# A change to a kernel

A Trainium2 kernel in raw Bass. Each change is traced through the code before it is run; then its result is given, and at the end why.

## The inputs

From the reference program:

~~~python
D_MODEL = 1024
BATCH = 1
SEQ = 512
DEPTH = 1
N_MIXERS = 2
EPS = 1e-6
DSW_PATTERNS = ((128, 1), (512, 4), (2048, 16))
DSW_GROUPS = len(DSW_PATTERNS)
DSW_HEADS = 16
DSW_HEAD_DIM = D_MODEL // DSW_HEADS
DSW_IN_DIM = 3 * DSW_GROUPS * DSW_HEADS * DSW_HEAD_DIM
GLA_HEADS = 4
GLA_DK = D_MODEL // 2
GLA_DV = D_MODEL
GLA_HK = GLA_DK // GLA_HEADS
GLA_HV = GLA_DV // GLA_HEADS
GLA_GATE_RANK = 16
GLA_TAU = 16.0
GLA_CHUNK = 64
GLA_SPLITS = (GLA_DK, 2 * GLA_DK, 2 * GLA_DK + GLA_DV, 2 * GLA_DK + GLA_DV + GLA_GATE_RANK)
GLA_IN_DIM = 2 * GLA_DK + 2 * GLA_DV + GLA_GATE_RANK
FFN_DIM = 2816
CONV_WIDTH = 3
N_ATTN_LAYERS = (DEPTH + 1) // N_MIXERS
N_GLA_LAYERS = DEPTH // N_MIXERS
kernel_name = "hybrid_dilated_attn_gla_convffn_adaln"
_drawn_inputs = setup_inputs
def setup_inputs(seed: int = 0) -> dict:
    key = jax.random.key(seed)
    ks = jax.random.split(key, 20)
    D, F = D_MODEL, FFN_DIM
    def nrm(k, shape, scale):
        return jax.random.normal(k, shape, jnp.float32) * scale
    return {
        "x": nrm(ks[0], (BATCH, SEQ, D), 1.0),
        "c": nrm(ks[1], (BATCH, D), 1.0),
        "w_ada": nrm(ks[2], (DEPTH, D, 6 * D), 0.5 * D ** -0.5),
        "b_ada": nrm(ks[3], (DEPTH, 6 * D), 0.01),
        "norm_mix": 1.0 + nrm(ks[4], (DEPTH, D), 0.01),
        "norm_ffn": 1.0 + nrm(ks[5], (DEPTH, D), 0.01),
        "attn_w_in": nrm(ks[6], (N_ATTN_LAYERS, D, DSW_IN_DIM), D ** -0.5),
        "attn_w_out": nrm(ks[7], (N_ATTN_LAYERS, D, D), D ** -0.5),
        "gla_w_in": nrm(ks[8], (N_GLA_LAYERS, D, GLA_IN_DIM), D ** -0.5),
        "gla_w_gate": nrm(ks[9], (N_GLA_LAYERS, GLA_GATE_RANK, GLA_DK), GLA_GATE_RANK ** -0.5),
        "gla_b_gate": nrm(ks[10], (N_GLA_LAYERS, GLA_DK), 0.01),
        "gla_norm": 1.0 + nrm(ks[11], (N_GLA_LAYERS, GLA_HV), 0.01),
        "gla_w_out": nrm(ks[12], (N_GLA_LAYERS, GLA_DV, D), GLA_DV ** -0.5),
        "ffn_w_up": nrm(ks[13], (DEPTH, D, 2 * F), D ** -0.5),
        "ffn_conv_w": nrm(ks[14], (DEPTH, CONV_WIDTH, F), CONV_WIDTH ** -0.5),
        "ffn_conv_b": nrm(ks[15], (DEPTH, F), 0.01),
        "ffn_w_down": nrm(ks[16], (DEPTH, F, D), F ** -0.5),
        "norm_final": 1.0 + nrm(ks[17], (D,), 0.01),
    }
def setup_inputs(seed=0):
    import zlib
    import numpy as np
    out = dict(_drawn_inputs(seed))
    spreads = {}
    factors = {'b_ada': 6.331, 'norm_mix': 8.0, 'norm_ffn': 8.0, 'ffn_conv_b': 8.0, 'norm_final': 5.746}
    for name, (base, spread) in spreads.items():
        noise = np.random.default_rng([zlib.crc32(name.encode()), seed]).standard_normal(out[name].shape)
        drawn = base * np.exp(spread * noise) if base else spread * noise
        out[name] = __import__('jax').numpy.asarray(drawn.astype(out[name].dtype))
    for name, factor in factors.items():
        out[name] = (out[name] * factor).astype(out[name].dtype)
    return out
~~~

## The kernel

This version passes the check below. Parts that the changes do not touch are left out, as marked.

~~~python
from contextlib import ExitStack
import concourse.bass as bass
from concourse import mybir
F32 = mybir.dt.float32
F32R = mybir.dt.float32r
ACT = mybir.ActivationFunctionType
ALU = mybir.AluOpType
AX = mybir.AxisListType
P = 128
T = 512
D = 1024
KT = D // P
NT = T // P
H, E = 16, 64
PAIRS = H // 2
GROUPS = 3
FF = 2816
FT = FF // P
HALF = T // 2
QUAD = 32
EPS = 1e-6
SCORE_SCALE = float(E) ** -0.5
MASKED = -3.0e38
ROOT_STEPS = 6
MIX_STEPS = 8
STRIPS = 3 * GROUPS
RING = 3
QKV_STRIPS = PAIRS * STRIPS
OUT_STRIPS = KT
FRAW, FRING = 2, 4
UP_STRIPS = 2 * FT
PT_RING = 4
MOD = 6 * KT
MIDDLE = (2, 6)
MOD1 = 2 * KT
ADA1 = ((0, 2), (2, 4), (4, 6), (6, 8))
ROWS_A = MOD + 2 * KT
ROWS_B = 4 * FT
def strip_of(s):
    if s < GROUPS:
        return "v", s
    return "qk"[(s - GROUPS) % 2], (s - GROUPS) // 2
def in_order(group, which, src, dst):
    if which == "v" or (group == 0 and which == "k"):
        return src, dst
    if group == 0:
        return (src.rearrange("p (b j r) -> p b j r", b=NT, r=4),
                dst.rearrange("p (b r j) -> p b j r", b=NT, r=4))
    return src.rearrange("p (j r) -> p j r", r=4), dst.rearrange("p (r j) -> p j r", r=4)
def decoder_layer(nc, x, c, w_ada, b_ada, norm_mix, norm_ffn, attn_w_in, attn_w_out,
# ... lines 51 to 60 left out
    with ctx:
        def tensor(scope, name, shape, dt=F32):
            return scope.enter_context(nc.sbuf_tensor(name, shape, dt))
        def sem(name):
            return ctx.enter_context(nc.semaphore(name))
# ... lines 66 to 68 left out
        wl = tensor(ctx, "wl", [P, FRING, KT, P], F32R)
# ... lines 70 to 75 left out
        mod = tensor(ctx, "mod", [P, MOD])
# ... lines 77 to 117 left out
        xn2 = tensor(scope_f, "xn2", [P, 4, HALF])
        xs2 = tensor(scope_f, "xs2", [P, 2, HALF])
        fh = tensor(scope_f, "fh", [P, KT, T], F32R)
        fl = tensor(scope_f, "fl", [P, KT, T], F32R)
# ... lines 122 to 135 left out
        banks = [ctx.enter_context(nc.psum_tensor(f"bank{i}", [P, T], F32)) for i in range(8)]
# ... lines 137 to 151 left out
        low_done = [sem("low_done0"), sem("low_done1")]
# ... lines 153 to 156 left out
        hh_done, hl_done = sem("hh_done"), sem("hl_done")
# ... lines 158 to 173 left out
        fh_ready, fl_ready, fstrip_done = sem("fh_ready"), sem("fl_ready"), sem("fstrip_done")
# ... lines 175 to 182 left out
        def turns_before(n):
            return 0 if isinstance(n, int) and n == 0 else 6 * n - 4
        SCORE_AT = {0: 0, 2: 1, 4: 2, 6: 3}
        TURN_V_AT = {3: 0, 5: 1, 7: 2}
        ADA_READ_AT = {0: 0, 1: 1, 2: 2, 3: 3, 5: 4, 6: 5, 7: 6, 8: 7}
        ADA_AT = 10
        TURN_P_AT = {12: 0, 14: 1, 15: 2, 16: 3}
        PV_AT = {14: 0, 15: 1, 16: 2, 17: 3}
        HALVES = 2 * STRIPS
        TURN_V_FIRST = {6: 0, 7: 1, 8: 2}
        ADA_READ_FIRST = {4: 0, 5: 1, 6: 2, 7: 3, 12: 4, 13: 5, 14: 6, 15: 7}
        ADA_FIRST = 17
        FILL_AT = {1: 3, 3: 3, 5: 3, 7: 10, 12: 3, 14: 1, 15: 1, 17: 4}
        OUT_AHEAD = 4
# ... lines 197 to 200 left out
        def start_bank(c):
            return banks[(5, 6, 7, 4)[c]]
        BACK_AT = {4: (0,), 5: (1,), 6: (2, 3), 7: (4, 5, 6, 7)}
        def out_part(t, m):
            return t[:, m % 4, T * (m // 4):T * (m // 4 + 1)]
        def outer_before(t):
            return t if t < MIDDLE[1] else t - (MIDDLE[1] - MIDDLE[0])
        def low_of(t):
            if MIDDLE[0] <= t < MIDDLE[1]:
                return middle_low, t - MIDDLE[0] + 1
            return hl_done, outer_before(t) + 1
        def y_bank(o):
            return banks[(o + 4) % 8]
        def is_first(n):
            return isinstance(n, int) and n == 0
        def is_last(n):
            return isinstance(n, int) and n == PAIRS - 1
        def qkv_bank(n, par, s):
            return banks[s] if is_first(n) and s in (2, 3) else proj[(par + s) % 2]
        def qkv_slot(n, s):
            return RING if is_first(n) and s == RING else s % RING
        def split_at(n, h):
            if h % 2:
                return None
            if is_first(n) and h < 8:
                return h // 2 + 3 if h < 6 else None
            return h // 2 + 2
        def out_slot(o):
            return {2: 3, 3: 2}.get(o, o % FRING)
        def ada1_slice(c, t):
            if c < 2:
                return ada1[:, c, t]
            return (x_nat, xr_nat)[c - 2][:, t // 2, D // 2 * (t % 2):D // 2 * (t % 2 + 1)]
        def of_tiles(t, lo, hi):
            return t[:, 0:MOD1].rearrange("p (g t) -> p g t", g=2)[:, :, lo:hi]
        def columns(eng, at, n):
            return slice(at, at + n) if isinstance(at, int) else bass.ds(at, n)
        def bodies(eng, body):
            body(0, 0, True, False)
            with eng.Fori(0, (PAIRS - 2) // 2) as m:
                body(2 * m + 1, 1, True, True)
                body(2 * m + 2, 0, True, True)
            body(PAIRS - 1, 1, True, True)
            body(PAIRS, 0, False, True)
        def p_blocks(j):
            tiles = (2 * (j % 2), 2 * (j % 2) + 1)
            return [(b, part) for b in tiles for part in range(2) if not (j == 0 and b == 0 and part == 0)]
        def tile_of(t, f):
            at = slice(f, f + 1) if isinstance(f, int) else bass.ds(f, 1)
            return t[:, at].rearrange("p a n -> p (a n)")
        def tap(k, f):
            return cols_b[:, FT * k + f:FT * k + f + 1] if isinstance(f, int) else cols_b[:, bass.ds(FT * k + f, 1)]
        def split_slot(split, j, u, value, ready, dst):
            slot = u % FRING
            if dst is wh:
                if isinstance(j, int) and j < FRING:
                    free = (tail_done, FRING + j + 1)
                else:
                    free = (fstrip_done, j - FRING + 1)
                split(fraw_in[u % FRAW], value, raw[:, u % FRAW], wh[:, slot], free, ready)
            else:
                split(fh_ready, j + 1, raw[:, u % FRAW], wh[:, slot], wl[:, slot], ready)
        def split_ffn(split, i, u, ready, dst):
            split_slot(split, 4 * i + u + 3, (u + 3) % FRING, 16 * (2 * i + (u + 3) // 2 + 1), ready, dst)
        def split_down(split, k, u, pair, ready, dst):
            split_slot(split, UP_STRIPS + k + 3, (u + 3) % FRING, 16 * (UP_STRIPS // 2 + pair + 2 + u % 2), ready, dst)
        def split_out(split, o, ready, dst):
            g = QKV_STRIPS + o
            if dst is wh:
                last = {2: None, 3: QKV_STRIPS, 6: QKV_STRIPS + 4, 7: QKV_STRIPS + 3}.get(o, g - FRING + 1)
                split(raw_in[g % RING], 16 * (g // RING + 1), raw[:, g % RING], wh[:, out_slot(o)],
                      last and (strip_done, last), ready)
            else:
                split(h_ready, g + 1, raw[:, g % RING], wh[:, out_slot(o)], wl[:, out_slot(o)], ready)
        def split_first(split, j, ready, dst):
            if dst is wh:
                split(fraw_in[j], 16, raw[:, j], wh_first[:, j], (strip_done, QKV_STRIPS + OUT_AHEAD), ready)
            else:
                split(fh_ready, j + 1, raw[:, j], wh_first[:, j], wl_first[:, j], ready)
        def downs(eng, down):
            down(0, 0, 0)
            down(1, 1, 0)
            with eng.Fori(0, (FT - 6) // 4) as m:
                for u in range(4):
                    down(4 * m + 2 + u, (2 + u) % FRING, 2 * m + 1 + u // 2)
            for k in range(FT - 4, FT):
                down(k, k % FRING, k // 2)
        @block.sync
        def _(sp):
# ... lines 290 to 293 left out
            def load_ada1(c):
                lo, hi = ADA1[c]
                for t in range(KT):
                    if c == 2:
                        sp.wait_ge(xr_done, 2)
                        sp.wait_ge(pool_xr_done, 2)
                        sp.wait_ge(start_turned, KT)
                    if c == 3:
                        sp.wait_ge(start_turned, 2 * KT + 1)
                    sp.dma_start(ada1_slice(c, t).rearrange("p (g n) -> p g n", g=2), ada1_src[:, t, :, P * lo:P * hi]
                                 ).then_inc(ada1_in[4 * c + t // 2], 16)
            def load_first(s):
                sp.dma_start(raw[:, s], w_qkv[:, :, 2 * GROUPS * D + s * D:2 * GROUPS * D + s * D + P]
                             ).then_inc(raw_in[s], 16)
# ... lines 308 to 342 left out
            def up_columns(f, u):
                return w_up[:, :, columns(sp, FF * u + P * f, P)]
# ... lines 345 to 348 left out
            with sp.Fori(1, FT) as f:
                for u in range(2):
                    src = up_columns(f, u)
                    sp.wait_ge(fh_ready, 2 * f + u - FRAW + 1)
                    sp.wait_ge(fl_ready, 2 * f + u - FRAW + 1)
                    sp.dma_start(raw[:, u], src).then_inc(fraw_in[u], 16)
            with sp.Fori(0, FT // 2) as m:
                for u in range(2):
                    j = UP_STRIPS + 2 * m + u
                    src = w_down[columns(sp, 2 * m + u, 1)].rearrange("a p n -> p (a n)")
                    sp.wait_ge(fh_ready, j - FRAW + 1)
                    sp.wait_ge(fl_ready, j - FRAW + 1)
                    sp.dma_start(raw[:, u].rearrange("p t n -> p (t n)"), src).then_inc(fraw_in[u], 16)
            sp.wait_ge(act_l_done, FT)
# ... lines 363 to 370 left out
        def _(pool):
# ... lines 372 to 410 left out
            for hf in range(2):
                for t in range(0, KT, 2):
                    tokens = slice(HALF * hf, HALF * (hf + 1))
                    pool.wait_ge(shifted, (KT * hf + t) // 2 + 1)
                    nc.gpsimd.tensor_tensor(fl[:, t, tokens], xs2[:, t // 2 % 2], fh[:, t, tokens].bitcast(F32),
                                            ALU.subtract).then_inc(low_done[0], 1)
            pool.wait_ge(gained, 2)
            pool.wait_ge(rstd_step, 3)
# ... lines 419 to 423 left out
        def _(pe):
# ... lines 425 to 444 left out
            def start_modulation(c):
                lo, hi = ADA1[c]
                if c == 1:
                    pe.wait_ge(pool_acc1_step, KT - 1)
                else:
                    pe.wait_ge(acc1_step, KT * max(c, 1))
                for i in range(2 * (hi - lo)):
                    at = P * (2 * lo + i)
                    last = nc.tensor.transpose(start_bank(c)[:, P * i:P * (i + 1)], acc1[:, at:at + P],
                                               ident[:])
                last.then_inc(mod1_done, 1)
# ... lines 456 to 476 left out
            def half_strip(bank, slot, half, xh, xl):
                for t in range(half * KT // 2, (half + 1) * KT // 2):
                    nc.tensor.matmul(bank[:], wl[:, slot, t], xh[:, t], start=(t == 0), stop=False)
                    nc.tensor.matmul(bank[:], wh[:, slot, t], xh[:, t], start=False, stop=False)
                    last = nc.tensor.matmul(bank[:], wh[:, slot, t], xl[:, t], start=False, stop=(t == KT - 1))
                return last
# ... lines 483 to 504 left out
            def turn_values(n, par, g):
                k, use = g % 2, g // 2
                pe.wait_ge(strip_taken, STRIPS * n + g + 1)
                if not (isinstance(n, int) and n == 0 and use == 0):
                    pe.wait_ge(turn_taken[k], turns_before(n) + use)
                src = v_t[:, (par + g) % 2]
                for b in range(NT):
                    keys = src[:, P * b:P * (b + 1)] if g == 0 else src[:, b:T:4]
                    last = nc.tensor.transpose(turn[k][:, P * b:P * (b + 1)], keys, ident[:])
                last.then_inc(turned[k], 1)
            def sum_ada(n):
                pe.wait_ge(acc_step, KT * (n + 1))
                pe.wait_ge(turn_taken[1], turns_before(n) + 1)
                for j in range(NT):
                    last = nc.tensor.transpose(turn[1][:, P * j:P * (j + 1)], acc[:, P * j:P * (j + 1)], ident[:])
                last.then_inc(turned[1], 1)
            def turn_probs(n, u, before):
                hd, j, k = u % 2, u // 2, u % 2
                pe.wait_ge(scaled, 8 * (n - 1) + u + 1)
                pe.wait_ge(turn_taken[k], turns_before(n) + before + j)
                for i, (b, part) in enumerate(p_blocks(j)):
                    last = nc.tensor.transpose(turn[k][:, P * i:P * (i + 1)],
                                               probs[:, hd, j // 2, b, P * part:P * (part + 1)], ident[:])
                last.then_inc(turned[k], 1)
            def weigh_values(n, par, u, before):
# ... lines 530 to 545 left out
                last.then_inc(pv_done, 1)
            def out_tiles(o, tiles, tokens=slice(0, T)):
                bank, slot = out_banks[o % 4], out_slot(o)
                for t in tiles:
                    nc.tensor.matmul(bank[:, tokens], wl[:, slot, t], oh[:, t, tokens], start=(t == 0), stop=False)
                    nc.tensor.matmul(bank[:, tokens], wh[:, slot, t], oh[:, t, tokens], start=False, stop=False)
                    last = nc.tensor.matmul(bank[:, tokens], wh[:, slot, t], ol[:, t, tokens], start=False,
                                            stop=(t == KT - 1))
                return last
            def sum_squares(hf):
                pe.wait_ge(sq_added, OUT_STRIPS - 1 + (OUT_STRIPS - OUT_AHEAD) * hf)
                for i in (2 * hf, 2 * hf + 1):
                    last = nc.tensor.matmul(squares[:, i:i + 1], sq_sum[:, P * i:P * (i + 1)], ones[:, 0:1],
                                            start=True, stop=True)
                last.then_inc(sq_summed, 1)
            def spread_root(hf):
                pe.wait_ge(diag_done, 2 * (hf + 1))
                nc.tensor.matmul(o_acc[hf][:, 0:HALF], ones[:], diag[:, HALF * hf:HALF * (hf + 1)],
                                 start=True, stop=True).then_inc(spread_done, 1)
            def begin_out(steps):
                for o, t in steps:
                    if t == 0:
                        pe.wait_ge(l_ready, QKV_STRIPS + o + 1)
                        if o < 2:
                            pe.wait_ge(strip_taken, QKV_STRIPS - 1 + o)
                        else:
                            pe.wait_ge(masked, 4 * PAIRS + 1)
                    if o == 0:
                        pe.wait_ge(ol_done, t + 1)
                    out_tiles(o, (t,))
# ... lines 576 to 598 left out
                            for u in (2 * PV_AT[h], 2 * PV_AT[h] + 1):
                                weigh_values(n, 1 - par, u, before)
                        if h in TURN_P_AT:
                            for u in (2 * TURN_P_AT[h], 2 * TURN_P_AT[h] + 1):
                                turn_probs(n, u, before)
                    if attend and not project and h in FILL_AT:
                        begin_out(fill_steps[filled:filled + FILL_AT[h]])
                        filled += FILL_AT[h]
            bodies(pe, body)
            pe.wait_ge(ol_done, PAIRS)
            for o in range(OUT_AHEAD):
                out_tiles(o, (KT - 1,)).then_inc(strip_done, 1)
            for hf in range(2):
                tokens = slice(HALF * hf, HALF * (hf + 1))
                for o in range(OUT_AHEAD, OUT_STRIPS):
                    if hf == 0:
                        pe.wait_ge(l_ready, QKV_STRIPS + o + 1)
                    pe.wait_ge(x1_done, o - OUT_AHEAD + 1 if hf == 0 else o + 1)
                    out_tiles(o, range(KT), tokens).then_inc(tail_done, 1)
                    if hf == 1 and o == OUT_AHEAD:
                        sum_squares(0)
                    if hf == 1 and o == OUT_AHEAD + 1:
                        spread_root(0)
            pe.wait_ge(fl_ready, 2)
            for hf in range(2):
                tokens = slice(HALF * hf, HALF * (hf + 1))
                for t in range(KT):
                    if hf == 0 and t == 2:
                        sum_squares(1)
                    if hf == 0 and t == 6:
                        spread_root(1)
                    pe.wait_ge(low_done[t % 2], (KT * hf + t) // 2 + 1)
                    for j in range(2):
                        nc.tensor.matmul(banks[j][:, tokens], wl_first[:, j, t], fh[:, t, tokens], start=(t == 0), stop=False)
                        nc.tensor.matmul(banks[j][:, tokens], wh_first[:, j, t], fh[:, t, tokens], start=False, stop=False)
                        last = nc.tensor.matmul(banks[j][:, tokens], wh_first[:, j, t], fl[:, t, tokens],
                                                start=False, stop=(t == KT - 1))
                        if hf == 1 and t == KT - 1:
                            last.then_inc(fstrip_done, 1)
            def up(i):
                for w in range(2):
                    for u in range(2):
                        j = 4 * i + 2 * w + u
                        f = 2 * i + w
                        if isinstance(j, int) and j < 2:
                            continue
                        pe.wait_ge(fl_ready, j + 1)
                        if u == 0 and not (isinstance(i, int) and i == 0):
                            pe.wait_ge(gated, f - 1)
                        bank, slot = banks[2 * w + u], 2 * w + u
                        for t in range(KT):
                            nc.tensor.matmul(bank[:], wl[:, slot, t], fh[:, t], start=(t == 0), stop=False)
                            nc.tensor.matmul(bank[:], wh[:, slot, t], fh[:, t], start=False, stop=False)
                            last = nc.tensor.matmul(bank[:], wh[:, slot, t], fl[:, t], start=False, stop=(t == KT - 1))
                        last.then_inc(fstrip_done, 1)
            up(0)
            with pe.Fori(1, FT // 2) as i:
                up(i)
            def down(k, u, pair):
# ... lines 658 to 660 left out
                slot = u
                pe.wait_ge(fl_ready, UP_STRIPS + k + 1)
                pe.wait_ge(act_l_done, k + 1)
                for o in range(KT):
                    if static and k == 0 and o in (4, 6):
                        pe.wait_ge(gated, FT - 1 + (o == 6))
                    start = static and k == 0
                    at = slice(k, k + 1) if static else bass.ds(k, 1)
                    xh = act_h[:, at].rearrange("p a n -> p (a n)")
                    xl = act_l[:, at].rearrange("p a n -> p (a n)")
                    y = y_bank(o)
                    nc.tensor.matmul(y[:], wl[:, slot, o], xh, start=start, stop=False)
                    nc.tensor.matmul(y[:], wh[:, slot, o], xh, start=False, stop=False)
                    last = nc.tensor.matmul(y[:], wh[:, slot, o], xl, start=False, stop=False)
                last.then_inc(fstrip_done, 1)
            downs(pe, down)
            pe.wait_ge(fl_ready, UP_STRIPS + FT)
            pe.wait_ge(act_l_done, FT)
            for o in range(KT):
                for k in (FT - 2, FT - 1):
                    slot = k % FRING
                    nc.tensor.matmul(y_bank(o)[:], wl[:, slot, o], act_h[:, k], start=False, stop=False)
                    nc.tensor.matmul(y_bank(o)[:], wh[:, slot, o], act_h[:, k], start=False, stop=False)
                    last = nc.tensor.matmul(y_bank(o)[:], wh[:, slot, o], act_l[:, k], start=False, stop=(k == FT - 1))
# ... lines 685 to 692 left out
        def _(act):
# ... lines 694 to 705 left out
            nc.scalar.activation(warm[:, 2:3], ones[:, 0:1], ACT.Sqrt)
            def root_of(q, lo, hi):
                act.wait_ge(norm_step, 1 if q == 0 else ROOT_STEPS + 2 * q - 1)
                nc.scalar.activation(root[:, 2, lo:hi], root[:, 1, lo:hi], ACT.Sqrt).then_inc(root_done, 1)
            root_of(0, 0, NT)
            for t in range(KT):
# ... lines 712 to 719 left out
            def split_h(sem_in, value, src, dst, free, done):
                act.wait_ge(sem_in, value)
                if free is not None:
                    act.wait_ge(*free)
                nc.scalar.activation(dst, src, ACT.Copy).then_inc(done, 1)
            def split_qkv(n, s):
                g = STRIPS * n + s
                free = None if isinstance(g, int) and g <= RING else (strip_done, g - RING + 1)
                slot = qkv_slot(n, s)
                split_h(raw_in[s % RING], 16 * (GROUPS * n + s // RING + 1), raw[:, s % RING], wh[:, slot],
                        free, h_ready)
            def weigh_ada1(t):
                act.wait_ge(ada1_in[4 + t // 2], 32)
                for k in (t, t + 1):
                    nc.scalar.activation(ada1_slice(1, k), ada1_slice(1, k), ACT.Copy, scale=cond[:, 4, k:k + 1]
                                         ).then_inc(weighted, 1)
            def start_high(c):
                act.wait_ge(mod_step, 2 * (c + 1))
                for t in range(*ADA1[c]):
                    nc.scalar.activation(hh[:, t], xr[:, t], ACT.Identity, bias=mod[:, t:t + 1],
                                         scale=gain[:, 0, t:t + 1]).then_inc(hh_done, 1)
                    if t in range(*MIDDLE):
                        act.wait_ge(*low_of(t - 2))
                        nc.scalar.activation(xn[:, t % 2], xr[:, t], ACT.Identity, bias=mod[:, t:t + 1],
                                             scale=gain[:, 0, t:t + 1]).then_inc(middle_xn, 1)
# ... lines 745 to 754 left out
            def take_turn(n, use, dst):
                act.wait_ge(turned[1], turns_before(n) + use + 1)
                nc.scalar.activation(dst, turn[1][:], ACT.Copy).then_inc(turn_taken[1], 1)
            def body(n, par, project, attend):
                before = 2 if project else 0
                for h in range(HALVES):
# ... lines 761 to 776 left out
                    if attend:
                        if h in SCORE_AT:
# ... lines 779 to 781 left out
                            for b in (2 * (d % 2), 2 * (d % 2) + 1):
                                for hd in range(2):
                                    tile = probs[:, hd, side, b, (P if d == 0 and b == 0 else 0):HALF]
                                    last = nc.scalar.activation(tile, tile, ACT.Exp, bias=nmax[:, side, b, hd:hd + 1],
                                                                scale=SCORE_SCALE, accum_out=stat[:, side, b, 1, hd:hd + 1])
# ... lines 787 to 805 left out
            def square(e):
                o, tokens = X1_STEPS[e]
                act.wait_ge(x1_done, e + 1)
                if e >= 3:
                    act.wait_ge(sq_added, e - 2)
                nc.scalar.activation(sq2[:, e % 2, tokens] if e else sq_sum[:], xT[:, o, tokens], ACT.Square
                                     ).then_inc(sq_done, 1)
            def high_part(hf, t):
                tokens = slice(HALF * hf, HALF * (hf + 1))
                n = KT * hf + t
                act.wait_ge(xn_done, outer_before(KT) + n + 1)
                shift = mod[:, 3 * KT + t:3 * KT + t + 1]
                nc.scalar.activation(fh[:, t, tokens], xn2[:, t % 4], ACT.Identity, bias=shift).then_inc(hh_done, 1)
                if t % 2 == 0:
                    if n >= 4:
                        act.wait_ge(low_done[0], (n - 4) // 2 + 1)
                    nc.scalar.activation(xs2[:, t // 2 % 2], xn2[:, t % 4], ACT.Identity, bias=shift).then_inc(shifted, 1)
            for o in range(OUT_AHEAD):
                split_out(split_h, OUT_AHEAD + o, h_ready, wh)
                square(o)
            for e in range(4, 8):
                square(e)
                if e == 5:
                    split_first(split_h, 0, fh_ready, wh)
            root_of(1, NT, NT + 2)
            split_first(split_h, 1, fh_ready, wh)
            square(8)
            square(9)
            for t in range(3):
                high_part(0, t)
            square(10)
            high_part(0, 3)
            split_slot(split_h, 2, 2, 32, fh_ready, wh)
            square(11)
            high_part(0, 4)
            root_of(2, NT + 2, 2 * NT)
            for t in range(5, KT):
                high_part(0, t)
            for t in range(KT):
                high_part(1, t)
            def gate_branch(f):
                act.wait_ge(tap0_done, f + 1)
                if not (isinstance(f, int) and f == 0):
                    act.wait_ge(act_l_done, f)
                nc.scalar.activation(gate[:], gate_in[:], ACT.Silu).then_inc(gate_done, 1)
                act.wait_ge(gated, f + 1)
                nc.scalar.activation(tile_of(act_h, f), gate[:], ACT.Copy).then_inc(act_h_done, 1)
            def up(i):
                for w in range(2):
                    f = 2 * i + w
                    for u in range(2):
                        j = 4 * i + 2 * w + u
                        split_ffn(split_h, i, 2 * w + u, fh_ready, wh)
                        if u == 0 and not (isinstance(f, int) and f == 0):
                            gate_branch(f - 1)
                        if u == 1:
                            act.wait_ge(fstrip_done, j)
                            nc.scalar.activation(gate_in[:], banks[2 * w][:], ACT.Identity, bias=tap(3, f),
                                                 scale=tap(2, f)).then_inc(tap2_done, 1)
            up(0)
            with act.Fori(1, FT // 2) as i:
                up(i)
            gate_branch(FT - 1)
            def down(k, u, pair):
                if not (isinstance(k, int) and k >= FT - 3):
                    split_down(split_h, k, u, pair, fh_ready, wh)
            downs(act, down)
            nc.scalar.activation(warm[:, 1:2], ones[:, 0:1], ACT.Sqrt)
            for m in range(2 * NT):
# ... lines 875 to 877 left out
                if m in (5, 7):
                    pair = (m - 5) // 2
                    act.wait_ge(rstd_step, 2 + 3 * pair)
                    lo = 2 * NT + 2 * pair
                    nc.scalar.activation(root[:, 2, lo:lo + 2], root[:, 1, lo:lo + 2], ACT.Sqrt).then_inc(root_o_done, 1)
            for i in (2, 3):
                act.wait_ge(gained, NT)
# ... lines 885 to 888 left out
        def _(dve):
            dve.wait_ge(cond_step, 1)
            nc.vector.tensor_scalar(cond[:, 2], cond[:, 1], 1.0, None, ALU.add).then_inc(cond_step, 1)
            dve.wait_ge(cond_step, 2)
            nc.vector.reciprocal(cond[:, 3], cond[:, 2]).then_inc(cond_step, 1)
# ... lines 894 to 896 left out
            def accumulate(c):
                lo, hi = ADA1[c]
                part = acc1[:, 2 * P * lo:2 * P * hi]
                for t in range(KT):
                    if t % 2 == 0:
# ... lines 902 to 905 left out
                    else:
                        dve.wait_ge(acc1_step, KT * max(c - 1, 0) + t)
                        nc.vector.scalar_tensor_tensor(part, ada1_slice(c, t), cond[:, 4, t:t + 1], part,
                                                       ALU.mult, ALU.add).then_inc(acc1_step, 1)
            def add_square(e):
                tokens = X1_STEPS[e][1]
                dve.wait_ge(sq_done, e + 1)
                if e >= 2:
                    dve.wait_ge(sq_added, e - 1)
                nc.vector.tensor_tensor(sq_sum[:, tokens], sq_sum[:, tokens], sq2[:, e % 2, tokens], ALU.add
                                        ).then_inc(sq_added, 1)
            def first_root():
                v, y = root[:, 1, 0:NT], root[:, 3, 0:NT]
                nc.vector.tensor_scalar(v, root[:, 0, 0:NT], 1.0 / D, EPS, ALU.mult, ALU.add).then_inc(norm_step, 1)
                dve.wait_ge(root_done, 1)
                nc.vector.reciprocal(y, root[:, 2, 0:NT]).then_inc(norm_step, 1)
# ... lines 922 to 933 left out
            for i in range(2):
                nc.vector.tensor_scalar(xr_nat[:, i], x_nat[:, i], root[:, ROOT_STEPS, i:i + 1], None, ALU.mult
                                        ).then_inc(xr_done, 1)
            def split_l(ready, value, src, high, dst, done):
                dve.wait_ge(ready, value)
                nc.vector.tensor_tensor(dst, src, high.bitcast(F32), ALU.subtract).then_inc(done, 1)
            def split_qkv(n, s):
                split_l(h_ready, STRIPS * n + s + 1, raw[:, s % RING], wh[:, qkv_slot(n, s)],
                        wl[:, qkv_slot(n, s)], l_ready)
            dve.sem_inc(masked, 1)
            dve.sem_inc(o_summed, 1)
            def start_gains(c):
# ... lines 946 to 955 left out
                nc.vector.scalar_tensor_tensor(gain[:, 0, lo:hi], mod[:, KT + lo:KT + hi], 1.0,
                                               cols_a[:, MOD + lo:MOD + hi], ALU.add, ALU.mult).then_inc(mod_step, 1)
                dve.wait_ge(mod_step, 2 * (c + 1))
            def start_tiles(c):
                for t in range(*ADA1[c]):
                    dve.wait_ge(start_taken, KT + 2 + t + 1)
                    if t >= 2:
                        dve.wait_ge(*low_of(t - 2))
                    nc.vector.tensor_scalar(xn[:, t % 2], xr[:, t], gain[:, 0, t:t + 1], mod[:, t:t + 1],
                                            ALU.mult, ALU.add).then_inc(xn_done, 1)
                    dve.wait_ge(xn_done, outer_before(t) + 1)
                    dve.wait_ge(hh_done, t + 1)
                    nc.vector.tensor_tensor(hl[:, t], xn[:, t % 2], hh[:, t].bitcast(F32), ALU.subtract
                                            ).then_inc(hl_done, 1)
# ... lines 970 to 975 left out
            dve.wait_ge(const_done, 16)
            nc.vector.tensor_scalar(other[:], banks[7][:, 0:P], 1.0, -MASKED, ALU.subtract, ALU.mult).then_inc(same_done, 1)
            dve.wait_ge(same_done, 2)
            nc.vector.tensor_tensor(mask[:, 1, P:HALF], mask[:, 1, P:HALF], other[:], ALU.min).then_inc(same_done, 1)
            dve.wait_ge(same_done, 3)
            split_qkv(0, 2)
# ... lines 982 to 987 left out
            def take_turn(n, use, dst):
                dve.wait_ge(turned[0], turns_before(n) + use + 1)
                nc.vector.tensor_copy(dst, turn[0][:]).then_inc(turn_taken[0], 1)
# ... lines 991 to 1005 left out
            def weigh(units):
                for u in units:
                    hd, j = u % 2, u // 2
                    side = j // 2
                    for b in (2 * (j % 2), 2 * (j % 2) + 1):
                        tile = probs[:, hd, side, b, (P if j == 0 and b == 0 else 0):HALF]
                        last = nc.vector.tensor_scalar(tile, tile, mix[:, 5, side, b, hd:hd + 1], None, ALU.mult)
                    last.then_inc(scaled, 1)
            def body(n, par, project, attend):
                before = 2 if project else 0
                for h in range(HALVES):
# ... lines 1017 to 1041 left out
                    if attend:
                        if h in SCORE_AT:
                            mask_scores(n, SCORE_AT[h])
                        if h == 8:
# ... lines 1046 to 1054 left out
                            dve.wait_ge(mix_dve, MIX_STEPS * (n - 1) + 1)
                            nc.vector.tensor_tensor(mix[:, 1], stat[:, :, :, 0], mix[:, 0], ALU.subtract).then_inc(mix_dve, 1)
                            nc.vector.tensor_tensor(mix[:, 2], swap[:, ::-1, :, 0], mix[:, 0],
                                                    ALU.subtract).then_inc(mix_dve, 1)
                        if h == 9:
                            dve.wait_ge(mix_act, n)
                            nc.vector.tensor_tensor(mix[:, 5], stat[:, :, :, 1], mix[:, 3], ALU.mult).then_inc(mix_dve, 1)
                            nc.vector.tensor_tensor(mix[:, 6], swap[:, ::-1, :, 1], mix[:, 4], ALU.mult).then_inc(mix_dve, 1)
                            dve.wait_ge(mix_dve, MIX_STEPS * (n - 1) + 5)
                            nc.vector.tensor_tensor(mix[:, 7], mix[:, 5], mix[:, 6], ALU.add).then_inc(mix_dve, 1)
                            dve.wait_ge(mix_dve, MIX_STEPS * (n - 1) + 6)
                            nc.vector.reciprocal(mix[:, 8], mix[:, 7]).then_inc(mix_dve, 1)
# ... lines 1067 to 1075 left out
                    if is_last(n) and h == HALVES - 2:
                        split_out(split_l, 2, l_ready, wl)
                    if attend and not project and h == 0:
                        split_out(split_l, 3, l_ready, wl)
                if attend:
                    dve.wait_ge(oa_copied, n)
                    nat = "p (b j r) -> p b j r"
                    nc.vector.tensor_tensor(o_sum[:].rearrange(nat, b=NT, r=4), o_a[:].rearrange(nat, b=NT, r=4),
                                            o_acc[1][:].rearrange("p (r b j) -> p b j r", b=NT, r=4),
                                            ALU.add).then_inc(o_summed, 1)
                    dve.wait_ge(oh_done, n)
                    at = bass.ds(n - 1, 1)
                    nc.vector.tensor_tensor(ol[:, at].rearrange("p a n -> p (a n)"), o_sum[:],
                                            oh[:, at].rearrange("p a n -> p (a n)").bitcast(F32),
                                            ALU.subtract).then_inc(ol_done, 1)
            bodies(dve, body)
            dve.wait_ge(turn_taken[1], turns_before(PAIRS - 1) + 2)
            nc.vector.tensor_tensor(mod[:, MOD1:MOD], mod_raw[:, MOD1:MOD], cols_a[:, MOD1:MOD], ALU.add
                                    ).then_inc(mod_step, 1)
            dve.wait_ge(mod_step, 2 * len(ADA1) + 1)
            nc.vector.scalar_tensor_tensor(gain[:, 1], mod[:, 4 * KT:5 * KT], 1.0, cols_a[:, MOD + KT:MOD + 2 * KT],
                                           ALU.add, ALU.mult).then_inc(mod_step, 1)
            dve.wait_ge(mod_step, 2 * len(ADA1) + 2)
            def add_attention(e):
                o, tokens = X1_STEPS[e]
                if e < OUT_AHEAD:
                    dve.wait_ge(strip_done, QKV_STRIPS + o + 1)
                else:
                    dve.wait_ge(tail_done, e - OUT_AHEAD + 1)
                nc.vector.scalar_tensor_tensor(xT[:, o, tokens], out_banks[o % 4][:, tokens],
                                               mod[:, 2 * KT + o:2 * KT + o + 1], xT[:, o, tokens],
                                               ALU.mult, ALU.add).then_inc(x1_done, 1)
                if e not in (0, 1, 8):
                    add_square(e - 1)
            def second_root(hf):
                lo = NT + 2 * hf
                dve.wait_ge(sq_summed, hf + 1)
                nc.vector.tensor_scalar(root[:, 1, lo:lo + 2], squares[:, 2 * hf:2 * hf + 2], 1.0 / D, EPS,
                                        ALU.mult, ALU.add).then_inc(norm_step, 1)
                dve.wait_ge(root_done, 2 + hf)
                nc.vector.reciprocal(root[:, ROOT_STEPS, lo:lo + 2], root[:, 2, lo:lo + 2]).then_inc(norm_step, 1)
                dve.wait_ge(norm_step, ROOT_STEPS + 2 * (hf + 1))
                for i in (2 * hf, 2 * hf + 1):
                    nc.vector.tensor_scalar(diag[:, P * i:P * (i + 1)], ident[:], root[:, ROOT_STEPS, NT + i:NT + i + 1],
                                            None, ALU.mult).then_inc(diag_done, 1)
            def second_norm(hf, t):
                tokens = slice(HALF * hf, HALF * (hf + 1))
                if t == 0:
                    dve.wait_ge(spread_done, hf + 1)
                n = KT * hf + t
                if n >= 4:
                    dve.wait_ge(low_done[1] if t % 2 else shifted, (n - 4) // 2 + 1)
                nc.vector.scalar_tensor_tensor(xn2[:, t % 4], xT[:, t, tokens], gain[:, 1, t:t + 1],
                                               o_acc[hf][:, 0:HALF], ALU.mult, ALU.mult).then_inc(xn_done, 1)
                if t in (2, 4, 6, 7):
                    odd = t - 1 if t < 7 else 7
                    dve.wait_ge(hh_done, KT * (hf + 1) + odd + 1)
                    nc.vector.scalar_tensor_tensor(fl[:, odd, tokens], xn2[:, odd % 4], mod[:, 3 * KT + odd:3 * KT + odd + 1],
                                                   fh[:, odd, tokens].bitcast(F32), ALU.add, ALU.subtract
                                                   ).then_inc(low_done[1], 1)
            for o in range(OUT_AHEAD):
                add_attention(o)
                split_out(split_l, OUT_AHEAD + o, l_ready, wl)
            for e in range(4, 8):
                add_attention(e)
                if e == 5:
                    split_first(split_l, 0, fl_ready, wl)
            add_square(7)
            second_root(0)
            split_first(split_l, 1, fl_ready, wl)
            add_attention(8)
            add_attention(9)
            for t in range(3):
                second_norm(0, t)
            add_attention(10)
            second_norm(0, 3)
            split_slot(split_l, 2, 2, 32, fl_ready, wl)
            add_attention(11)
            add_square(11)
            second_norm(0, 4)
            second_root(1)
            for t in range(5, KT):
                second_norm(0, t)
            for t in range(KT):
                second_norm(1, t)
            def gate_branch(f, w):
                dve.wait_ge(gate_done, f + 1)
                dve.wait_ge(fstrip_done, 2 * f + 2)
                nc.vector.tensor_tensor(gate[:], gate[:], banks[2 * w + 1][:], ALU.mult).then_inc(gated, 1)
                dve.wait_ge(act_h_done, f + 1)
                nc.vector.tensor_tensor(tile_of(act_l, f), gate[:], tile_of(act_h, f).bitcast(F32),
                                        ALU.subtract).then_inc(act_l_done, 1)
            def up(i):
                for w in range(2):
                    f = 2 * i + w
                    for u in range(2):
                        split_ffn(split_l, i, 2 * w + u, fl_ready, wl)
                        if u == 0 and not (isinstance(f, int) and f == 0):
                            gate_branch(f - 1, 1 - w)
                        if u == 1:
                            for back, done, before in ((1, tap1_done, tap2_done), (2, tap0_done, tap1_done)):
                                dve.wait_ge(before, f + 1)
                                nc.vector.scalar_tensor_tensor(gate_in[:, back:T], banks[2 * w][:, 0:T - back],
                                                               tap(2 - back, f), gate_in[:, back:T],
                                                               ALU.mult, ALU.add).then_inc(done, 1)
            up(0)
            with dve.Fori(1, FT // 2) as i:
                up(i)
            gate_branch(FT - 1, 1)
            def down(k, u, pair):
                if not (isinstance(k, int) and k >= FT - 3):
                    split_down(split_l, k, u, pair, fl_ready, wl)
            downs(dve, down)
            def add_ffn(o, tokens=slice(0, T)):
                dve.wait_ge(y_done, o + 1)
                nc.vector.scalar_tensor_tensor(xT[:, o, tokens], y_bank(o)[:, tokens], mod[:, 5 * KT + o:5 * KT + o + 1],
                                               xT[:, o, tokens], ALU.mult, ALU.add).then_inc(x2_done, 1)
            def last_root(pair):
                lo = 2 * NT + 2 * pair
                at = slice(2 * pair, 2 * pair + 2)
                dve.wait_ge(ssq_done, NT + 2 * (pair + 1))
                nc.vector.tensor_tensor(root[:, 0, lo:lo + 2], ssq_o[:, at, 0], ssq_o[:, at, 1], ALU.add).then_inc(rstd_step, 1)
                dve.wait_ge(rstd_step, 3 * pair + 1)
                nc.vector.tensor_scalar(root[:, 1, lo:lo + 2], root[:, 0, lo:lo + 2], 1.0 / D, EPS, ALU.mult, ALU.add
                                        ).then_inc(rstd_step, 1)
                dve.wait_ge(root_o_done, pair + 1)
                nc.vector.reciprocal(root[:, ROOT_STEPS, lo:lo + 2], root[:, 2, lo:lo + 2]).then_inc(rstd_step, 1)
                dve.wait_ge(rstd_step, 3 * pair + 3)
            def add_gain(m):
                dve.wait_ge(ssq_done, m + 1)
                nc.vector.tensor_tensor(out_part(out_n, m), y_bank(m)[:], nfin[:, T * (m // 4):T * (m // 4 + 1)], ALU.mult
                                        ).then_inc(gained, 1)
            def output(m):
                nc.vector.scalar_tensor_tensor(out_part(out_n, m), y_bank(m)[:],
                                               root[:, ROOT_STEPS, 2 * NT + m % 4:2 * NT + m % 4 + 1],
                                               nfin[:, T * (m // 4):T * (m // 4 + 1)], ALU.mult, ALU.mult
                                               ).then_inc(out_done, 1)
# ... lines 1213 to 1218 left out
            add_gain(1)
            add_ffn(7, slice(0, HALF))
            add_ffn(7, slice(HALF, T))
            add_gain(2)
# ... lines 1223 to 1229 left out
_INS = ["x", "c", "w_ada", "b_ada", "norm_mix", "norm_ffn", "attn_w_in", "attn_w_out",
        "ffn_w_up", "ffn_conv_w", "ffn_conv_b", "ffn_w_down", "norm_final"]
def kernel(**inputs):
# ... lines 1233 to 1237 left out
    for name in _INS:
        a = np.ascontiguousarray(inputs[name])
        arrays[f"in_{name}"] = a
        args.append(nc.dram_tensor(f"in_{name}", a.shape, mybir.dt.from_np(a.dtype), kind="ExternalInput").ap())
    shape = (1, T, D)
    args.append(nc.dram_tensor("out_x", shape, F32, kind="ExternalOutput").ap())
# ... lines 1244 to 1247 left out
~~~

## The check

Each version is built for the chip and then run in the instruction-level simulator with its race detector on. The run must end, and the outputs must be finite and agree with the reference within bounds. A version can fail by a data race, a semaphore race, a deadlock, NaN or inf, wrong values, a read of memory that it has not written, or a refusal by the build. The simulator fills memory that was never written with NaN and refuses most reads of bytes that still belong to an earlier tile.

## Change 1, to the kernel above

~~~diff
--- before.py
+++ after.py
@@ -623,7 +623,7 @@
             for hf in range(2):
                 tokens = slice(HALF * hf, HALF * (hf + 1))
                 for t in range(KT):
-                    if hf == 0 and t == 2:
+                    if hf == 0 and t == 3:
                         sum_squares(1)
                     if hf == 0 and t == 6:
                         spread_root(1)
@@ -838,8 +838,9 @@
             split_slot(split_h, 2, 2, 32, fh_ready, wh)
             square(11)
             high_part(0, 4)
+            high_part(0, 5)
             root_of(2, NT + 2, 2 * NT)
-            for t in range(5, KT):
+            for t in range(6, KT):
                 high_part(0, t)
             for t in range(KT):
                 high_part(1, t)
@@ -1107,11 +1108,13 @@
                                                ALU.mult, ALU.add).then_inc(x1_done, 1)
                 if e not in (0, 1, 8):
                     add_square(e - 1)
-            def second_root(hf):
+            def second_mean(hf):
                 lo = NT + 2 * hf
                 dve.wait_ge(sq_summed, hf + 1)
                 nc.vector.tensor_scalar(root[:, 1, lo:lo + 2], squares[:, 2 * hf:2 * hf + 2], 1.0 / D, EPS,
                                         ALU.mult, ALU.add).then_inc(norm_step, 1)
+            def second_root(hf):
+                lo = NT + 2 * hf
                 dve.wait_ge(root_done, 2 + hf)
                 nc.vector.reciprocal(root[:, ROOT_STEPS, lo:lo + 2], root[:, 2, lo:lo + 2]).then_inc(norm_step, 1)
                 dve.wait_ge(norm_step, ROOT_STEPS + 2 * (hf + 1))
@@ -1127,12 +1130,12 @@
                     dve.wait_ge(low_done[1] if t % 2 else shifted, (n - 4) // 2 + 1)
                 nc.vector.scalar_tensor_tensor(xn2[:, t % 4], xT[:, t, tokens], gain[:, 1, t:t + 1],
                                                o_acc[hf][:, 0:HALF], ALU.mult, ALU.mult).then_inc(xn_done, 1)
-                if t in (2, 4, 6, 7):
-                    odd = t - 1 if t < 7 else 7
-                    dve.wait_ge(hh_done, KT * (hf + 1) + odd + 1)
-                    nc.vector.scalar_tensor_tensor(fl[:, odd, tokens], xn2[:, odd % 4], mod[:, 3 * KT + odd:3 * KT + odd + 1],
-                                                   fh[:, odd, tokens].bitcast(F32), ALU.add, ALU.subtract
-                                                   ).then_inc(low_done[1], 1)
+            def odd_low(hf, t):
+                tokens = slice(HALF * hf, HALF * (hf + 1))
+                dve.wait_ge(hh_done, KT * (hf + 1) + t + 1)
+                nc.vector.scalar_tensor_tensor(fl[:, t, tokens], xn2[:, t % 4], mod[:, 3 * KT + t:3 * KT + t + 1],
+                                               fh[:, t, tokens].bitcast(F32), ALU.add, ALU.subtract
+                                               ).then_inc(low_done[1], 1)
             for o in range(OUT_AHEAD):
                 add_attention(o)
                 split_out(split_l, OUT_AHEAD + o, l_ready, wl)
@@ -1141,23 +1144,35 @@
                 if e == 5:
                     split_first(split_l, 0, fl_ready, wl)
             add_square(7)
+            second_mean(0)
             second_root(0)
             split_first(split_l, 1, fl_ready, wl)
             add_attention(8)
             add_attention(9)
-            for t in range(3):
-                second_norm(0, t)
+            second_norm(0, 0)
+            second_norm(0, 1)
+            second_norm(0, 2)
+            odd_low(0, 1)
             add_attention(10)
             second_norm(0, 3)
-            split_slot(split_l, 2, 2, 32, fl_ready, wl)
             add_attention(11)
+            odd_low(0, 3)
             add_square(11)
             second_norm(0, 4)
+            split_slot(split_l, 2, 2, 32, fl_ready, wl)
+            second_norm(0, 5)
+            odd_low(0, 5)
+            second_mean(1)
+            second_norm(0, 6)
             second_root(1)
-            for t in range(5, KT):
-                second_norm(0, t)
-            for t in range(KT):
+            second_norm(0, 7)
+            odd_low(0, 7)
+            for t in range(0, KT, 2):
                 second_norm(1, t)
+                if t:
+                    odd_low(1, t - 1)
+                second_norm(1, t + 1)
+            odd_low(1, KT - 1)
             def gate_branch(f, w):
                 dve.wait_ge(gate_done, f + 1)
                 dve.wait_ge(fstrip_done, 2 * f + 2)
~~~

### Trace

1. Hunks in order.
- PE: `sum_squares(1)` moves from t == 2 to t == 3; touches `sq_added`, `sq_summed`, `squares`, `low_done`.
- ACT: `high_part(0, 5)` moves ahead of `root_of(2, ...)`; touches `xn_done`, `hh_done`, `norm_step`, `root_done`.
- DVE: `second_root` is split into `second_mean` and `second_root`; touches `root`, `norm_step`, `diag_done`.
- DVE: the odd low part leaves `second_norm` and becomes `odd_low`; touches `fl`, `xn2`, `fh`, `low_done[1]`.
- DVE: calls are reordered; `split_slot(split_l, 2, ...)` comes later, and the hf = 1 loop is new.

2. New DVE order, with N = `second_norm`, L = `odd_low`: N(0,0), N(0,1), N(0,2), L(0,1), attention 10, N(0,3), attention 11, L(0,3), `add_square(11)`, N(0,4), split, N(0,5), L(0,5), mean(1), N(0,6), root(1), N(0,7), L(0,7). Then for hf = 1: t = 0 gives N0, N1; t = 2 gives N2, L1, N3; t = 4 gives N4, L3, N5; t = 6 gives N6, L5, N7; L7 comes last. All 16 N calls and 8 L calls appear once, each series in ascending order. `xn_done` and `low_done[1]` keep their meaning: `low_done[1]` is 1 to 4 for L(0,1..7) and 5 to 8 for L(1,1..7).

3. Does each L wait on the right `fh` writer? `hh_done >= KT * (hf + 1) + t + 1`. `start_high` gives 8 increments, so `high_part(hf, t)` brings it to 8 + n + 1: L(0,1) needs 10, L(0,5) needs 14, L(1,7) needs 24. The `high_part` order stays ascending. Each `high_part` waits `xn_done >= outer_before(KT) + n + 1` = 4 + n + 1, so the same wait also puts L's read of `xn2[:, t % 4]` after N's write. The operands are those of the old inline instruction, all SBUF plus a pointer scalar, and legal on VectorE.

4. Can N overwrite an `xn2` slot still being read? Odd t: `low_done[1] >= (n - 4) // 2 + 1`.
- N(0,5): n = 5, needs 1, L(0,1), slot 1.
- N(0,7): needs 2, L(0,3), slot 3.
- N(1,1): n = 9, needs 3, L(0,5).
- N(1,3): n = 11, needs 4, L(0,7).
- N(1,5): needs 5, L(1,1), issued at t = 2.
- N(1,7): n = 15, needs 6, L(1,3), issued at t = 4.
Each L is earlier in the DVE stream, so DVE never waits on its own future. Each L followed ACT's read through `hh_done`. Even t waits on `shifted`: N(0,4) needs 1, N(0,6) needs 2 (`high_part(0, 2)`), N(1,0) needs 3 (`high_part(0, 4)`), N(1,6) at n = 14 needs 6 (`high_part(1, 2)`). Those waits cover the `xs2` activation that reads the slot. The `fh` activation comes just before it on ScalarE, whose queue the Trainium skill ("PSUM — Partial Sum Buffer") states is strict FIFO. These lines are unchanged.

5. Does `sum_squares(1)` at t == 3 form a cycle? It precedes the t = 3 waits, so PE first needs t = 0, 1, 2: `low_done[0] >= 1`, `low_done[1] >= 1`, `low_done[0] >= 2`. Those come from pool on `shifted` 1 and 2 and from L(0,1). It then waits `sq_added >= 7 + 4` = 11, from `add_square(11)`. Ahead of that on DVE stand attention 10 and 11 (`tail_done` 7 and 8, issued before PE's loop) and L(0,3), needing `hh_done >= 12`. On ACT, `high_part(0, 3)` needs `xn_done >= 8` from N(0,3), after `square(10)`, which needs `x1_done >= 11` and `sq_added >= 8`. Both are met by then. `add_square(11)` needs `sq_done >= 12`. ACT reaches `square(11)` after `split_slot(split_h, 2, ...)`, which waits `fraw_in[0] >= 32` and `tail_done >= FRING + 2 + 1` = 7. `square(11)` needs `x1_done >= 12` from attention 11, issued before L(0,3). Nothing here waits for `sq_summed`.

6. Is the delayed DVE split needed earlier? It waits `fh_ready >= 3`, given by ACT before `square(11)`, and raises `fl_ready` to 3. The printed waiters are PE's `up(0)` with j = 2, after the whole loop, and SP's load at f = 2, u = 0 (`2 * 2 + 0 - 2 + 1` = 3). That load feeds ACT's `split_ffn`, after all `high_part` calls. The DMA that gives `fraw_in[0]` 32 (f = 1, u = 0) needs only `fl_ready >= 1`. The next printed write into `raw[:, 0]` waits for 3, so the later read is protected. `fl_ready` keeps its order: 1, 2, 3, then `up`. SP lines 345 to 348 are left out.

7. ACT `high_part(0, 5)` before `root_of(2)`: it needs `xn_done >= 10`, from N(0,5). N(0,5) now precedes mean(1) and needs only `low_done[1] >= 1` and the split. L(0,5) then gets `hh_done` 14. `high_part(0, 4)` needs `xn_done >= 9` and `low_done[0] >= 1`, both free of the root chain.

8. Root chain. mean(1) waits `sq_summed >= 2` from step 5 and raises `norm_step` from 8 to 9. The count follows from `root_of(1)` waiting 7 and `second_root(0)` waiting 8, so `first_root`, partly left out, must leave 6. `root_of(2)` waits `6 + 4 - 1` = 9 and writes `root[:, 2, 6:8]`. N(0,6) sits between and needs only `shifted >= 2`. It does not touch `norm_step`. root(1) waits `root_done >= 3`, raises `norm_step` to 10, waits `6 + 4` = 10, and writes `diag` columns 256 to 511, bringing `diag_done` to 4. `second_mean(0)` directly before `second_root(0)` reproduces the old sequence, and every wait of the old function survives in one half.

9. `spread_root(1)` at t == 6 waits `diag_done >= 4`. PE first passes t = 3 (`low_done[1] >= 2`, L(0,3)), t = 4 (`low_done[0] >= 3`, pool on `shifted` 3) and t = 5 (`low_done[1] >= 3`, L(0,5)). All are upstream of root(1) or independent of it. After it, t = 6 needs `low_done[0] >= 4`: `high_part(0, 6)` follows `root_of(2)` and needs `xn_done >= 11` from N(0,6) and `low_done[0] >= 2`. t = 7 needs L(0,7) at `hh_done` 16, from N(0,7). N(1,0) waits `spread_done >= 2`, which is reachable.

10. PSUM overlap. The banks behind `squares`, `o_acc` and `out_banks` are defined in left-out lines. Printed ordering: `sum_squares(1)` writes `squares[:, 2:4]` after `sq_added >= 11`, whose DVE instruction follows mean(0) and attention 11. mean(1) reads after `sq_summed`. The next PE writes outside `banks[0]` and `banks[1]` are `spread_root(1)`, behind `diag_done`, and `up(0)` into `banks[2]`. That follows the wait `low_done[1] >= 8` on L(1,7), the last of these DVE instructions. `spread_root(1)` writes `o_acc[1]` while N(0,7) may read `o_acc[0]`. The printed lines show these as two indices, and N(0,5) to N(0,7) could already overlap that matmul. mean(1) reads `squares` while PE writes `banks[0]` and `banks[1]`, a pairing the move does not add.

11. The hf = 1 PE waits: t = 1 needs `low_done[1] >= 9 // 2 + 1` = 5, L(1,1); t = 7 needs 8, L(1,7). `high_part(1, 6)` needs `low_done[0] >= 6` from pool on `shifted` 6. All are met, and no buffer or shape grows.

12. Weighing. No cycle was found, no counter changed meaning, and the arithmetic is unchanged. The riskiest new access is `high_part(0, 5)` ahead of `root_of(2)`, with L(0,5) reading `fh[:, 5]` and `xn2[:, 1]`. It is closed by N(0,5) preceding `second_mean(1)` and by `dve.wait_ge(hh_done, KT * (hf + 1) + t + 1)`. Remaining risk lies in the left-out bank assignments. The version should pass.

Verdict before the run: it passes the check (chance of passing: 90 in 100).

### Result

The version passed the check.

## Why change 1 passed

A near version deadlocked:

~~~text
DeadlockException: Deadlock detected!
simulate(): machine quiescent with 65 timeline(s) still parked — deadlock:
  core 0 I-2567: parked on SemWait { wait: SyncWait { sync_type: semaphore, id: 142, ant_name: Some("low_done1"), wait_mode: sem_ge_imm, wait_value: Some(3), wait_reg: None }, receive_overhead_ns: 29 }
  core 0 I-2586: parked on Devic
~~~

From that version to this one:

~~~diff
--- before.py
+++ after.py
@@ -839,6 +839,7 @@
             square(11)
             high_part(0, 4)
+            high_part(0, 5)
             root_of(2, NT + 2, 2 * NT)
-            for t in range(5, KT):
+            for t in range(6, KT):
                 high_part(0, t)
             for t in range(KT):
~~~

The weak place is the new DVE order, which puts `odd_low(0, 5)` before `second_mean(1)`. `odd_low(0, 5)` waits `hh_done >= 8 + 5 + 1` = 14, given by ACT's `high_part(0, 5)`. ACT's `root_of(2, NT + 2, 2 * NT)` waits `norm_step >= 6 + 4 - 1` = 9, given by `second_mean(1)`.

The rule comes from the code: each engine runs its stream in order, so no two waits may each depend on an increment queued behind the other side's wait. The line `high_part(0, 5)` ahead of `root_of(2, ...)` keeps this. It needs `xn_done >= 4 + 5 + 1` = 10 from `second_norm(0, 5)`, which DVE issues before `odd_low(0, 5)`.

In the near version `high_part(0, 5)` stood behind `root_of(2, ...)`. ACT waited for `norm_step` 9, DVE waited for `hh_done` 14, and each increment lay behind the other wait. `odd_low(0, 5)` gives the third increment of `low_done[1]`, so the count stayed at 2. The message shows I-2567 parked on `low_done1` for 3, likely PE's `pe.wait_ge(low_done[t % 2], ...)` at hf = 0, t = 5 (5 // 2 + 1 = 3), a wait downstream of the cycle.

The original kernel had that ACT order too, but there `second_root(1)` raised `norm_step` to 9 before DVE waited for 14. The chip was not run.

The trace in hindsight. Step 7 decided it: `high_part(0, 5)` gets `xn_done` 10 and gives `hh_done` 14 before `root_of(2)`. Step 12 ranked that move as the risk and never said that the new DVE order deadlocks without it.

Step 10 is false in "N(0,5) to N(0,7) could already overlap that matmul". In the original, `spread_root(1)` followed PE's wait `low_done[1] >= 3`, whose increment came inside `second_norm(0, 6)`, after N(0,5) had completed and N(0,6) had been issued. N(0,7) was the one issued later.

Steps 3, 6, 8 and 10 rested on left-out lines (calls of `start_high`, SP's first loads, `first_root`, bank assignments). The pass settles those counts and the bank doubt for the simulator.

To carry over. When a change moves a cross-engine wait earlier in one engine's stream, find the instruction that gives the awaited count and check that no wait ahead of it on its own engine needs an increment now queued behind the moved wait.
